# A change to a kernel

A Trainium2 kernel in raw Bass. Each change is traced through the code before it is run; then its result is given, and at the end why.

## The inputs

From the reference program:

~~~python
D_MODEL = 1024
BATCH = 1
SEQ = 256
DEPTH = 2
N_HEADS = 16
N_KV_GROUPS = 2
HEADS_PER_GROUP = N_HEADS // N_KV_GROUPS
HEAD_DIM = 64
N_KV_PARTS = 6
N_BRANCH = 3
L_CMP = 32
STRIDE_CMP = 16
L_SLC = 64
N_SEL = 16
WINDOW = 512
Q_CHUNK = 64
CONV_WIDTH = 31
FFN_HIDDEN = -(-(8 * D_MODEL) // (3 * 256)) * 256
EPS = 1e-6
NEG = -1e30
FORCE = 1e9
DEPTH_2 = 1
N_MEM = 256
D_MIX = D_MODEL
ML_HEADS = 4
ML_DH = D_MIX // 2 // ML_HEADS
ML_W = ML_HEADS * ML_DH
ML_CHUNK = 64
CONV_W = 4
FX_HEADS = 8
FX_DH = (D_MIX - ML_W) // FX_HEADS
FX_W = FX_HEADS * FX_DH
Q_BLOCK = 128
X_HEADS = 4
X_DH = D_MODEL // X_HEADS
D_FF = 4 * D_MODEL
IN_SIZES = (2 * ML_W, ML_W, ML_W, ML_HEADS, ML_HEADS, FX_W, FX_W, FX_W, FX_HEADS)
IN_COLS = 4 * ML_W + 2 * ML_HEADS + 3 * FX_W + FX_HEADS
_drawn_inputs = setup_inputs
def setup_inputs(seed=0):
    out = dict(first_inputs(seed))
    for name, value in second_inputs(seed + 1).items():
        if name != "x":
            out[name + "_2"] = value
    return out
def setup_inputs(seed=0):
    import zlib
    import numpy as np
    out = dict(_drawn_inputs(seed))
    spreads = {}
    factors = {'a_ln_b': 3.12,
     'cmp_pos_k': 8.0,
     'b_norm': 4.921,
     'ml_conv_b_2': 8.0,
     'ml_b_i_2': 64.0,
     'ml_b_f_2': 34.936,
     'fx_b_f_2': 26.168,
     'ln_x_2': 5.077,
     'ln_mem_2': 3.583}
    for name, (base, spread) in spreads.items():
        noise = np.random.default_rng([zlib.crc32(name.encode()), seed]).standard_normal(out[name].shape)
        drawn = base * np.exp(spread * noise) if base else spread * noise
        out[name] = __import__('jax').numpy.asarray(drawn.astype(out[name].dtype))
    for name, factor in factors.items():
        out[name] = (out[name] * factor).astype(out[name].dtype)
    return out
~~~

## The kernel

This version passes the check below. Parts that the changes do not touch are left out, as marked.

~~~python
from contextlib import ExitStack
import concourse.bass as bass
from concourse import mybir
F32 = mybir.dt.float32
F32R = mybir.dt.float32r
ACT = mybir.ActivationFunctionType
ALU = mybir.AluOpType
AX = mybir.AxisListType
P = 128
S, D = 256, 1024
TT = S // P
KT = D // P
# ... lines 13 to 18 left out
HEADS, GROUPS, DH = 16, 2, 64
# ... lines 20 to 33 left out
CONV, FFN0, NSA, FFN1, MEM, MID, IN2, CROSS, FF, LAST = range(10)
def build_kernel(nc, a, out):
# ... lines 36 to 41 left out
    with ctx:
# ... lines 43 to 52 left out
        xn_both = sb("xn", [P, 2, KT, S], F32R)
        xn = xn_both[:, 0, :, :], xn_both[:, 1, :, :]
# ... lines 55 to 68 left out
        vecT = sb("vecT", [P, P])
# ... lines 70 to 102 left out
        bank = [ctx.enter_context(nc.psum_tensor(f"bank{i}", [P, 512], F32)) for i in range(8)]
# ... lines 104 to 175 left out
        xn_hi = sem("xn_hi")
# ... lines 177 to 206 left out
        xn_ready = sem("xn_ready")
# ... lines 208 to 293 left out
        def chunk(stage, parts, by=None, to_split=True, cols=SLOT):
# ... lines 295 to 297 left out
            freed.append(by or (slots_used, 1 + sum(sm is slots_used for sm, _ in freed)))
# ... lines 299 to 331 left out
        def ffn_chunks(which, acc):
            stage, w, down = f"ffn{which}", a["ffn_w_in"][which], a["ffn_w_out"][which]
# ... lines 334 to 371 left out
        for c in range(4):
            wide("xq", a["w_xq_2"][0], 256 * c, 256, (q_done, 5 + c + 1))
        residual("xo", a["w_xo_2"][0], 20)
        for g in range(17):
            if g < 16:
                wide("ff_in", a["w_ff1_2"][0], 256 * g, 256, (up_done, UP0["ff"] + g + 1))
            if g:
                tall("ff_out", a["w_ff2_2"][0], 2 * g - 2, 28, D_FF // P)
        nth = [sum(is_split[:c]) for c in range(len(chunks))]
        of_split = [c for c in range(len(chunks)) if is_split[c]]
        def loads_through(c):
            return 16 * sum(len(chunks[i]) for i in range(c % RAWS, c + 1, RAWS))
        def lo_count(c):
            return split_lo, nth[c] + 1
        def splitter(emit):
            at = [0]
            def through(c):
                while at[0] <= min(c, len(chunks) - 1):
                    if is_split[at[0]]:
                        emit(at[0], nth[at[0]])
                    at[0] += 1
            return through
        stage_before = {FFN0: "pw2", NSA: "ffn0_out", FFN1: "b_out", MID: "ffn1_out", CROSS: "out2",
                        FF: "xo", LAST: "ff_out"}
        def last_before(k):
            return chunk_of[stage_before[k]][-1]
        turning = [CONV, FFN0, NSA, FFN1, IN2, MEM, CROSS, FF]
        gains = {CONV: [("a_norm", 0)], FFN0: [("ffn_norm", 0)], NSA: [("kv_norm", 0), ("b_norm", 0)],
                 FFN1: [("ffn_norm", 8)], IN2: [("ln1_2", 0)], MEM: [("ln_mem_2", 0)],
                 CROSS: [("ln_x_2", 0)], FF: [("ln2_2", 0)]}
# ... lines 402 to 408 stand in the diff
            if k == LAST:
                return [(t, c) for t in range(TT) for c in range(2)]
            return [(t, c) for c in range(2) for t in range(TT)]
        h_before, n = {}, 0
        for k in h_order:
            h_before[k] = n
            n += TT if k == IN2 else 2 * TT
        def h_part(k, t, c):
            return h_before[k] + ends(k).index((t, c)) + 1
        def h_count(k, t):
            return h_before[k] + t + 1 if k == IN2 else h_part(k, t, 1)
        diag_order = [FFN0, NSA, FFN1, IN2]
        r_order = [FFN0, NSA, FFN1, IN2]
        added = {FFN0: FFN0, NSA: NSA, FFN1: FFN1, IN2: MID, CROSS: CROSS, FF: FF}
        def acc_bank(k, t, c):
            return 2 * t if k == FFN1 and c == 0 else 4 + 2 * t + c
        def tok(t):
            return slice(P * t, P * t + P)
        block = ctx.enter_context(nc.Block())
        vec_loads, tap_loads, pos_loads = [], [], []
        for name, rows in VECS:
            s = a[name]
            vec_loads.append((vecs[col[name]:col[name] + rows, :],
                              s.rearrange("(k p) -> k p", p=P) if len(s.shape) == 1 else
                              s.rearrange("a (k p) -> (a k) p", p=P)))
        for rows in (slice(0, 16), slice(16, TAPS)):
            tap_loads.append((taps[rows, :], a["a_dw_w"][0][rows, :]))
        tap_loads.append((taps[TAPS:TAPS + TAPS2, :], a["ml_conv_w_2"][0]))
        for b, name in enumerate(("cmp_pos_k", "cmp_pos_v")):
            for g in range(2):
# ... lines 439 to 481 left out
        def _(pool):
# ... lines 483 to 537 left out
            root(NSA)
# ... lines 539 to 562 left out
        def _(sc):
# ... lines 564 to 567 left out
            def split(c, m):
# ... lines 569 to 571 left out
                n = used_cols[c]
                nc.scalar.activation(split_slot[m % SPLITS][0][:, 0:n], raw[c % RAWS][:, 0:n],
                                     ACT.Copy).then_inc(split_hi, 1)
            through = splitter(split)
            def square(k, src, t, ready):
                sc.wait_ge(*ready)
                nc.scalar.activation(scaled[:, t, :], src[:, t, :], ACT.Square, scale=D ** -0.5,
                                     accum_out=ssq[:, TT * k + t:TT * k + t + 1]).then_inc(ss_ready, 1)
            def h_square(k, t):
                square(k, h, t, (h_ready, h_count(k, t)))
            def diagonals_of(k):
                before = diag_order.index(k) - 1
                if before >= 0:
                    last = diag_order[before]
                    sc.wait_ge(*((r_turned, r_order.index(last) + 1) if last in r_order else (turned, 4)))
                for t in range(TT):
                    if k == IN2:
                        sc.wait_ge(rr_ready, 1)
                        scale = rr[:, t:t + 1]
                    else:
                        sc.wait_ge(rstd_ready, TT * k + t + 1)
                        scale = rstd[:, TT * k + t:TT * k + t + 1]
                    nc.scalar.activation(root_diag[:, t, :], ident[:, :], ACT.Copy,
                                         scale=scale).then_inc(root_diag_ready, 1)
            def take_hi(k, which=0, ns=range(4)):
                name, off = gains[k][which]
                for n in ns:
                    if which == 0:
                        sc.wait_ge(turned, 4 * turning.index(k) + n + 1)
                    if k == MEM:
# ... lines 602 to 610 stand in the diff
                take_hi(k, ns=(0, 1))
                through(last + 2)
                h_square(added[k], 0)
                take_hi(k, ns=(2, 3))
                h_square(added[k], 1)
                through(last + 3)
            for t in range(TT):
                square(CONV, h, t, (x_loaded[t], 16))
                sc.wait_ge(ss_ready, TT * CONV + t + 1)
                nc.scalar.activation(msq[:, TT * CONV + t:TT * CONV + t + 1], ssq[:, TT * CONV + t:TT * CONV + t + 1],
                                     ACT.Sqrt, bias=eps_col[:, :]).then_inc(first_root, 1)
            for dst, src in tap_loads:
                sc.dma_start(dst, src).then_inc(taps_loaded, 16)
            through(0)
            sc.wait_ge(pre_copied, 1)
            take_hi(CONV, ns=(0, 1))
            through(1)
            take_hi(CONV, ns=(2, 3))
            for dst, src in pos_loads:
                sc.dma_start(dst, src).then_inc(pos_loaded, 16)
            def conv_evac(n):
                ft = CONV_PE[n]
                sc.wait_ge(quad_done, n + 1)
                nc.scalar.activation(v[:, ft, :], bank[4 + n % 4][:, 0:S], ACT.Identity,
                                     bias=vecT[:, col["a_dw_b"] + ft:col["a_dw_b"] + ft + 1]
                                     ).then_inc(conv_out, 1)
            def square_about_pivot(j):
                sc.wait_ge(centred, j + 1)
                part = u[:, SQUARES[j], PAD:PAD + S]
                nc.scalar.activation(part, part, ACT.Square).then_inc(squared, 1)
# ... lines 641 to 648 left out
            for ft in range(KT):
# ... lines 650 to 657 left out
                nc.scalar.activation(softf[:, S * (ft % 4):S * (ft % 4) + S],
                                     bank[FIRST_BANK[ft][1] if ft < 2 else ft % 4][:, S:2 * S], ACT.Sigmoid,
                                     bias=vecT[:, col["a_pw1_b"] + 8 + ft:col["a_pw1_b"] + 9 + ft]
# ... lines 661 to 668 left out
            for t in range(TT):
                sc.wait_ge(quad_done, 6 + t)
                nc.scalar.activation(v[:, 7, tok(t)], bank[LAST_BANK[t]][:, tok(t)], ACT.Identity,
                                     bias=vecT[:, col["a_dw_b"] + 7:col["a_dw_b"] + 8]).then_inc(conv_out, 1)
# ... lines 673 to 681 left out
            for t in range(TT):
                for ft in range(KT):
# ... lines 684 to 686 left out
                    nc.scalar.activation(v[:, ft, tok(t)], v[:, ft, tok(t)], ACT.Silu,
                                         bias=vecT[:, col["a_ln_b"] + ft:col["a_ln_b"] + ft + 1],
                                         scale=vecT[:, col["a_ln_g"] + ft:col["a_ln_g"] + ft + 1]
                                         ).then_inc(silu_ready, 1)
                    if first or ft % 2:
                        part = (slice(None), slice(ft if first else ft - 1, ft + 1), tok(t))
                        sc.wait_ge(silu_ready, n + 1)
                        nc.scalar.activation(xn[0][part], v[part], ACT.Copy).then_inc(silu_hi, 1)
            def ffn_act(which, between=None):
                stage = f"ffn{which}"
                def copy_gate(ft):
                    b = slice(S * (ft % 4), S * (ft % 4) + S)
                    sc.wait_ge(first_tile, WIDE0[stage] // 2 + ft + 1)
                    nc.scalar.activation(softf[:, b], bank[2 * (ft % 2)][:, 0:S], ACT.Copy).then_inc(half_copied, 1)
                def copy_up(ft):
                    b = slice(S * (ft % 4), S * (ft % 4) + S)
                    sc.wait_ge(up_done, UP0[stage] + ft + 1)
                    if ft >= 4:
                        sc.wait_ge(ffa_ready, FT * which + ft - 3)
                    nc.scalar.activation(ptf[:, b], bank[2 * (ft % 2) + 1][:, 0:S], ACT.Copy).then_inc(half_copied, 1)
                def silu(ft):
                    b = slice(S * (ft % 4), S * (ft % 4) + S)
                    sc.wait_ge(gate_scaled, FT * which + ft + 1)
                    nc.scalar.activation(softf[:, b], softf[:, b], ACT.Silu).then_inc(gate_act, 1)
                def hidden_hi(ft):
# ... lines 712 to 715 left out
                    nc.scalar.activation(ffa[0][:, ft % 4, :], ptf[:, b], ACT.Copy).then_inc(ffa_hi, 1)
# ... lines 717 to 738 left out
            boundary(NSA)
            diagonals_of(NSA)
            def nsa_exp(i):
                s = scores_of(i)
                sc.wait_ge(shifted, i + 1)
                for n, piece in enumerate(NSA_PIECES):
                    x = nc.scalar.activation(s[:, piece], s[:, piece], ACT.Exp, scale=-1.0,
# ... lines 746 to 748 left out
            def cmp_exps(g):
                sc.wait_ge(cmp_shifted, g + 1)
                part = cmp_s[:, :, P * g:P * g + P]
                nc.scalar.activation(part, part, ACT.Exp, scale=DH ** -0.5).then_inc(cmp_exp, 1)
            sc.wait_ge(kv_done, 3)
            take_hi(NSA, 1)
            through(chunk_of["q"][0])
            sc.wait_ge(q_done, 1)
            nc.scalar.activation(gates_f, bank[4][0:48, 0:S], ACT.Copy).then_inc(gates_copied, 1)
# ... lines 758 to 767 left out
            for b in range(4):
                if b == 1:
                    sc.wait_ge(gates_turned, 1)
                    for t in range(TT):
                        x = nc.scalar.activation(gates[:, t, :], bank[4][:, S + 48 * t:S + 48 * t + 48], ACT.Sigmoid,
                                                 scale=rstd[:, TT * NSA + t:TT * NSA + t + 1])
# ... lines 774 to 779 left out
                if b == 0:
                    sc.wait_ge(phi_done, 3)
                    for e in range(2):
                        d = slice(DH * e, DH * e + DH)
                        nc.scalar.activation(cmp_k[d, :, e, 0:NCMP], bank[7][d, 64:64 + GROUPS * NCMP]
                                             .rearrange("p (g n) -> p g n", g=GROUPS), ACT.Copy)
                    nc.scalar.activation(cmp_v[:, :, :], bank[7][:, S:2 * S].rearrange("p (g c) -> p g c", g=GROUPS),
                                         ACT.Copy).then_inc(kv_act, 1)
            def nsa_evac(i):
# ... lines 789 to 792 left out
                if i in CMP_TURN:
                    nc.scalar.activation(cmp_t[:, CMP_TURN.index(i), P:S], bank[5][:, 384:512], ACT.Copy)
                if i % 2 == 0:
                    nc.scalar.activation(dst[:, 0:384], bank[4][:, 0:384], ACT.Copy).then_inc(pt_first, 1)
                nc.scalar.activation(dst[:, 384:768], bank[5][:, 0:384], ACT.Copy).then_inc(pt_second, 1)
            def out_hi(pv, dst, src):
                sc.wait_ge(pv_done, pv)
                nc.scalar.activation(dst, src, ACT.Copy).then_inc(o_hi, 1)
            nsa_exp(2)
            for p in range(HEADS // 2):
# ... lines 803 to 807 left out
                if p:
                    out_hi(2 * p, xn[0][:, p - 1, :], bank[6 + (p - 1) % 2][:, 0:S])
# ... lines 810 to 814 left out
            out_hi(HEADS, xn[0][:, HEADS // 2 - 1, :], bank[7][:, 0:S])
# ... lines 816 to 842 left out
            for t in range(TT):
                nc.scalar.activation(mlo[:, t, :], bank[6 + t][:, :], ACT.Sigmoid,
                                     scale=rr[:, t:t + 1]).then_inc(mlo_ready, 1)
# ... lines 846 to 854 left out
            def memory_evac(b):
# ... lines 856 to 858 left out
                nc.scalar.activation(dst, bank[XKV_BANK[b]][:, :], ACT.Copy).then_inc(xkv_act, 1)
# ... lines 860 to 877 left out
            def fx_exp(i):
                n, s = HEADS + i, soft[:, i % 3, :]
                sc.wait_ge(shifted, n + 1)
                nc.scalar.activation(s[:, 0:P], s[:, 0:P], ACT.Exp, scale=-1.0, bias=nmax[:, i % 2, 0:1],
                                     accum_out=rsum[:, i % 2, 0:1])
                nc.scalar.activation(s[:, P:3 * P], s[:, P:3 * P], ACT.Exp, scale=-1.0,
                                     bias=nmax[:, i % 2, 1:2],
                                     accum_out=rsum[:, i % 2, 1:2]).then_inc(exp_done, 1)
            def fx_evac(i):
# ... lines 887 to 892 left out
                nc.scalar.activation(fx_weights(i), bank[6 + i % 2][:, 0:3 * P],
                                     ACT.Copy).then_inc(pt_second, 1)
# ... lines 895 to 897 left out
            for i in range(FXH):
                fx_evac(i)
                if i == FXH - 1:
                    for t in range(TT):
                        sc.wait_ge(ml_turned, t + 1)
                        nc.scalar.activation(xn[0][:, 0:MLH, tok(t)], bank[2 * t][:, :].rearrange("p (h c) -> p h c", h=MLH),
                                             ACT.Copy).then_inc(o_hi, 1)
# ... lines 905 to 917 left out
            def x_exp(i):
                n = HEADS + FXH + i
                sc.wait_ge(shifted, n + 1)
                for t in range(TT):
                    x = nc.scalar.activation(soft[:, i % 2, S * t:S * t + S], bank[4 + i % 2][:, S * t:S * t + S],
                                             ACT.Exp, scale=rx[:, t:t + 1], bias=nmax[:, i % 2, 2 + t:3 + t],
                                             accum_out=rsum[:, i % 2, t:t + 1])
                x.then_inc(exp_done, 1)
            for b in range(4):
# ... lines 927 to 931 left out
                if b == 0:
                    nc.scalar.activation(qTf[:, 0:S], bank[0][:, 0:S], ACT.Copy)
                    x = nc.scalar.activation(qTf[:, S:2 * S], bank[7][:, S:2 * S], ACT.Copy)
                else:
                    x = nc.scalar.activation(qTf[:, 512 * b:512 * b + 512], bank[b][:, :], ACT.Copy)
                x.then_inc(q_ready, 1)
            def x_evac(i):
# ... lines 939 to 942 left out
                nc.scalar.activation(pt[:, i % 2, 0:512], bank[6 + i % 2][:, :], ACT.Copy).then_inc(pt_second, 1)
            def x_out_hi(i):
                out_hi(HEADS + FXH + i + 1, xn[0][:, 2 * i:2 * i + 2, :].rearrange("p f t -> p (f t)"), bank[i][:, :])
# ... lines 946 to 953 left out
            for g in range(D_FF // S):
                through(chunk_of["ff_in"][g] + 2)
                n = UP0["ff"] + g
                for j in range(2):
# ... lines 958 to 962 left out
                    nc.scalar.activation(softf[:, at:at + S], bank[2 * (g % 2) + j][:, 0:S], ACT.Copy).then_inc(half_copied, 1)
# ... lines 964 to 966 left out
                nc.scalar.activation(ffa[0][:, 2 * (g % 2):2 * (g % 2) + 2, :].rearrange("p f t -> p (f t)"),
                                     ptf[:, 512 * (g % 4):512 * (g % 4) + 512], ACT.Copy).then_inc(ffa_hi, 1)
            through(last_before(LAST) + 2)
            nc.scalar.activation(msq[:, 22:23], eps_col[:, :], ACT.Sqrt)
            def last_square(t, part, at, dst):
                sc.wait_ge(h_ready, at)
                nc.scalar.activation(ptf[:, 1024 * t + part.start:1024 * t + part.stop], h[:, t, part], ACT.Square,
                                     scale=D ** -0.5, accum_out=dst).then_inc(ss_ready, 1)
# ... lines 975 to 978 left out
            sc.wait_ge(rstd_ready, c + 1)
            nc.scalar.activation(scaled[:, 0, 0:512], scaled[:, 0, 0:512], ACT.Copy, scale=rstd[:, c:c + 1]
                                 ).then_inc(out_act, 1)
            last_square(1, slice(512, D), h_part(LAST, 1, 1), ssq[:, c + 2:c + 3])
            sc.wait_ge(ss_ready, c + 3)
            sc.wait_ge(last_sum, 1)
            nc.scalar.activation(msq[:, c + 2:c + 3], ssq[:, c + 2:c + 3], ACT.Sqrt, bias=msq[:, c + 1:c + 2]
                                 ).then_inc(last_root, 1)
            sc.wait_ge(gained, 2)
            sc.wait_ge(rstd_ready, c + 2)
            nc.scalar.activation(scaled[:, 1, 0:512], scaled[:, 1, 0:512], ACT.Copy, scale=rstd[:, c + 1:c + 2]
                                 ).then_inc(out_act, 1)
            sc.wait_ge(out_act, 2)
            sc.dma_start(out[0].rearrange("(t p) n -> p t n", p=P)[:, 1, 0:512], scaled[:, 1, 0:512]
                         ).then_inc(out_stored, 16)
        @block.vector
        def _(ve):
            links = [0]
            def link(x):
                links[0] += 1
                x.then_inc(dve_link, 1)
                ve.wait_ge(dve_link, links[0])
            def less_hi(dst, src, hi):
                return nc.vector.tensor_tensor(dst, src, hi.bitcast(F32), ALU.subtract)
            def split(c, m):
                ve.wait_ge(split_hi, m + 1)
                n, (hi, lo) = used_cols[c], split_slot[m % SPLITS]
                less_hi(lo[:, 0:n], raw[c % RAWS][:, 0:n], hi[:, 0:n]).then_inc(split_lo, 1)
            through = splitter(split)
# ... lines 1008 to 1021 stand in the diff
                if scale is None:
                    x = nc.vector.tensor_tensor(part, part, acc, ALU.add)
                else:
                    x = nc.vector.scalar_tensor_tensor(out=part, in0=acc, scalar=scale[:, t:t + 1], in1=part,
                                                       op0=ALU.mult, op1=ALU.add)
                x.then_inc(h_ready, 1)
            def boundary(k, of=None):
                a = added[k]
                last, scale = last_before(a), None
                if of is None:
                    add(a, 0, 0)
                    add(a, 1, 0)
                    through(last + 1)
                    take(k, ns=(0, 1))
                    if k == FFN0:
                        add_bias(1)
                    through(last + 2)
                    if k == FFN0:
                        ve.wait_ge(bias_added, 2 * TT)
                    add(a, 0, 1)
                    add(a, 1, 1)
                else:
                    scale = rstd[:, TT * of:TT * of + TT]
                    through(last + 1)
                    add(a, 0, 0, scale)
                    add(a, 1, 0, scale)
                    add(a, 0, 1, scale)
                    take(k, ns=(0, 1))
                    add(a, 1, 1, scale)
                take(k, ns=(2, 3))
# ... lines 1052 to 1061 left out
            for t in range(TT):
                ve.wait_ge(first_root, t + 1)
                nc.vector.reciprocal(rstd[:, TT * CONV + t:TT * CONV + t + 1],
                                     msq[:, TT * CONV + t:TT * CONV + t + 1]).then_inc(rstd_ready, 1)
                ve.wait_ge(rstd_ready, TT * CONV + t + 1)
                nc.vector.tensor_scalar(scaled[:, t, :], h[:, t, :], rstd[:, TT * CONV + t:TT * CONV + t + 1], None,
                                        ALU.mult).then_inc(x_scaled, 1)
            ve.wait_ge(pre_turned, 1)
            nc.vector.tensor_copy(vecT[:, 0:FIRST_VECS], bank[4][:, 0:FIRST_VECS]).then_inc(pre_copied, 1)
            ve.wait_ge(pre_copied, 1)
            through(0)
            take(CONV, ns=(0, 1))
            through(1)
            take(CONV, ns=(2, 3))
            def glu_pw1(ft):
# ... lines 1077 to 1079 left out
                nc.vector.scalar_tensor_tensor(
                    out=u[:, ft, PAD:PAD + S], in0=bank[ft % 4][:, 0:S], scalar=vecT[:, b:b + 1],
# ... lines 1082 to 1084 left out
            link(nc.vector.tensor_copy(vecT[:, FIRST_VECS:P], bank[4][:, FIRST_VECS:P]))
            both = vecT[:, col["ln1_2"]:col["ln1_2"] + KT]
            nc.vector.tensor_tensor(both, both, vecT[:, col["final_norm"]:col["final_norm"] + KT], ALU.mult)
# ... lines 1088 to 1107 left out
            def about_pivot(j):
# ... lines 1109 to 1113 left out
                nc.vector.tensor_tensor(part, v[:, SQUARES[j], :], pivot.unsqueeze(1).broadcast_to(
                    [P, len(range(KT)[SQUARES[j]]), S]), ALU.subtract).then_inc(centred, 1)
# ... lines 1116 to 1118 left out
            for j in range(TAPS):
# ... lines 1120 to 1132 left out
                for ft in CONV_DVE:
                    tap, dst, src = tapT[:, ft, j:j + 1], v[:, ft, :], u[:, ft, j:j + S]
                    b = col["a_dw_b"] + ft
                    if j == 0:
                        ve.wait_ge(glu_done, ft + 1)
                        x = nc.vector.tensor_scalar(dst, src, tap, vecT[:, b:b + 1], ALU.mult, ALU.add)
# ... lines 1139 to 1161 left out
            def last_about_pivot(t):
                ve.wait_ge(conv_out, 6 + t)
                ve.wait_ge(u_stored[5], 16)
                nc.vector.tensor_tensor(u[:, 7, PAD + P * t:PAD + P * t + P], v[:, 7, tok(t)], pivot[:, tok(t)],
                                        ALU.subtract).then_inc(centred, 1)
# ... lines 1167 to 1171 left out
            def centre(g, t):
                part = v[:, 2 * g:2 * g + 2, tok(t)]
                link(nc.vector.tensor_tensor(part, part, mean[:, tok(t)].unsqueeze(1).broadcast_to([P, 2, P]),
                                             ALU.subtract))
# ... lines 1176 to 1183 left out
            link(nc.vector.tensor_tensor(ln_rstd, bank[1][:, 0:S], offset, ALU.subtract))
# ... lines 1185 to 1188 left out
            def normalise(g, t):
                tiles = [slice(2 * g, 2 * g + 2)] if g or t else [slice(0, 1), slice(1, 2)]
                for fts in tiles:
                    part = v[:, fts, tok(t)]
                    scale = ln_rstd[:, tok(t)].unsqueeze(1).broadcast_to([P, fts.stop - fts.start, P])
                    nc.vector.tensor_tensor(part, part, scale, ALU.mult).then_inc(normed, 1)
            def silu_low(g, t):
                tiles = [slice(2 * g, 2 * g + 2)] if g or t else [slice(0, 1), slice(1, 2)]
                for fts in tiles:
                    part = (slice(None), fts, tok(t))
                    ve.wait_ge(silu_hi, NORMED[t][fts.stop - 1])
                    less_hi(xn[1][part], v[part], xn[0][part]).then_inc(silu_lo, 1)
# ... lines 1201 to 1234 left out
            def glu(which, between=None):
                stage = f"ffn{which}"
# ... lines 1237 to 1246 left out
                def hidden(ft):
# ... lines 1248 to 1253 left out
                    ve.wait_ge(ffa_hi, FT * which + ft + 1)
                    less_hi(ffa[1][:, ft % 4, :], ptf[:, b], ffa[0][:, ft % 4, :]).then_inc(ffa_ready, 1)
                for ft in range(FT):
# ... lines 1257 to 1261 left out
                    if ft == 1:
                        copy_rows((FFN0, FFN1)[which])
# ... lines 1264 to 1274 left out
            boundary(NSA, of=FFN0)
            ve.wait_ge(kv_done, 1)
            copy_rows(NSA)
# ... lines 1278 to 1293 left out
            take(NSA, 1)
# ... lines 1295 to 1303 left out
            for t in range(TT):
                nc.vector.tensor_scalar(vtok[:, t, :, :].rearrange("p b c -> p (b c)"), bank[6][:, S * t:S * t + S],
                                        rstd[:, TT * NSA + t:TT * NSA + t + 1], None, ALU.mult).then_inc(kv_dve, 1)
# ... lines 1307 to 1319 left out
            def nsa_shift(i):
# ... lines 1321 to 1324 left out
                for n, piece in enumerate(NSA_PIECES):
# ... lines 1326 to 1330 left out
                    x = nc.vector.tensor_tensor_reduce(out=scores_of(i)[:, piece], in0=src, in1=bias,
                                                       scale=-DH ** -0.5, scalar=3e38, op0=ALU.add, op1=ALU.min,
# ... lines 1333 to 1353 left out
            def nsa_out(ft):
                ve.wait_ge(o_hi, ft + 1)
                less_hi(xn[1][:, ft, :], bank[6 + ft % 2][:, 0:S], xn[0][:, ft, :]).then_inc(o_ready, 1)
# ... lines 1357 to 1359 left out
            def cmp_shift(g):
# ... lines 1361 to 1369 left out
                nc.vector.tensor_tensor(s, s, top.unsqueeze(3).broadcast_to([P, TT, 8, 16]),
                                        ALU.subtract).then_inc(cmp_shifted, 1)
# ... lines 1372 to 1424 left out
            for group in range(2):
# ... lines 1426 to 1436 left out
                for j in range(TAPS2):
                    for f in range(4):
# ... lines 1439 to 1441 left out
                        if j == 0:
                            b = col["ml_conv_b_2"] + ft
                            x = nc.vector.tensor_scalar(v[:, ft, :], src, tap, vecT[:, b:b + 1], ALU.mult, ALU.add)
# ... lines 1445 to 1497 left out
            link(nc.vector.scalar_tensor_tensor(out=row[:, 4:6, :], in0=row[:, 4:6, :], scalar=1.0,
                                                in1=row[:, 2:4, :], op0=ALU.subtract, op1=ALU.subtract))
            link(nc.vector.tensor_tensor(row[:, 6:8, :], row[:, 6:8, :], row[:, 4:6, :], ALU.subtract))
            link(nc.vector.scalar_tensor_tensor(out=row[:, 2:4, :], in0=row[:, 0:2, :], scalar=0.0,
                                                in1=row[:, 6:8, :], op0=ALU.min, op1=ALU.subtract))
# ... lines 1503 to 1508 left out
            link(nc.vector.scalar_tensor_tensor(out=row[:, 1, :], in0=row[:, 1, :], scalar=gate_bias[:, 2:3],
                                                in1=row[:, 5, :], op0=ALU.add, op1=ALU.subtract))
            link(nc.vector.tensor_tensor_scan(row[:, 6, :], one, row[:, 1, :], 0.0, ALU.mult, ALU.max))
            nc.vector.tensor_scalar(row[:, 7, :], row[:, 6, :], -1.0, None, ALU.mult)
            nc.vector.scalar_tensor_tensor(out=row[:, 2, :], in0=row[:, 5, :], scalar=-1.0, in1=row[:, 6, :],
                                           op0=ALU.mult, op1=ALU.subtract).then_inc(rows_done, 1)
# ... lines 1515 to 1522 left out
            nc.vector.tensor_tensor(term[64:64 + FXH, :], row[:, 3, :], row[:, 4, :],
                                    ALU.subtract).then_inc(term_part, 1)
# ... lines 1525 to 1555 left out
            def fx_shift(i):
# ... lines 1557 to 1561 left out
                nc.vector.tensor_tensor_reduce(out=s[:, 0:P], in0=b[:, 0:P], in1=causal[:, 0:P],
                                               scale=-DH ** -0.5, scalar=3e38, op0=ALU.add, op1=ALU.min,
                                               accum_out=nmax[:, i % 2, 0:1])
                nc.vector.tensor_tensor_reduce(out=s[:, P:3 * P], in0=b[:, P:3 * P], in1=causal[:, P:3 * P],
                                               scale=-DH ** -0.5, scalar=3e38, op0=ALU.add, op1=ALU.min,
# ... lines 1567 to 1606 left out
            for i in range(FXH):
# ... lines 1608 to 1618 left out
                if i == FXH - 1:
                    for t in range(TT):
                        ve.wait_ge(o_hi, HEADS // 2 + FXH // 2 + t)
                        less_hi(xn[1][:, 0:MLH, tok(t)], bank[2 * t][:, :].rearrange("p (h c) -> p h c", h=MLH),
                                xn[0][:, 0:MLH, tok(t)]).then_inc(ml_ready, 1)
# ... lines 1624 to 1644 left out
            def x_out(i):
                ve.wait_ge(o_hi, HEADS // 2 + FXH // 2 + TT + i + 1)
                less_hi(xn[1][:, 2 * i:2 * i + 2, :].rearrange("p f t -> p (f t)"), bank[i][:, :],
                        xn[0][:, 2 * i:2 * i + 2, :].rearrange("p f t -> p (f t)")).then_inc(o_ready, 1)
# ... lines 1649 to 1703 left out
        def _(te):
# ... lines 1705 to 1717 left out
            def mm3(dst, left, right, start, stop):
                mm(dst, left[0], right[0], start=start, stop=False)
                mm(dst, left[0], right[1], start=False, stop=False)
                return mm(dst, left[1], right[0], start=False, stop=stop)
            def part(pair, *index):
                return [x[index] for x in pair]
            ALL = slice(None)
            def turn_memory():
                for t in range(TT):
                    te.wait_ge(mem_scaled, t + 1)
                    for kt in range(KT):
                        x = nc.tensor.transpose(bank[kt // 2][:, S * (kt % 2) + P * t:S * (kt % 2) + P * t + P],
                                                memraw[:, t, P * kt:P * kt + P], ident[:, :])
                        if t == TT - 1 and kt % 2:
                            x.then_inc(turned, 1)
            def turn_half(k, half):
                for t in range(TT):
                    te.wait_ge(h_ready, h_part(added[k], t, half))
                    for kt in range(4 * half, 4 * half + 4):
                        x = nc.tensor.transpose(bank[kt // 2][:, S * (kt % 2) + P * t:S * (kt % 2) + P * t + P],
                                                h[:, t, P * kt:P * kt + P], ident[:, :])
                        if t == TT - 1 and kt % 2:
                            x.then_inc(turned, 1)
            def scale_rows(k):
                te.wait_ge(root_diag_ready, TT * diag_order.index(k) + TT)
                for t in range(TT):
                    x = mm(bank[7][:, P * t:P * t + P], ones[:, :], root_diag[:, t, :], start=True, stop=True)
                x.then_inc(r_turned, 1)
            def first_pair(k, stage, b):
                c, w = weights(stage, 0, KT)
# ... lines 1748 to 1755 stand in the diff
                            turn_half(k, 1)
# ... lines 1757 to 1772 stand in the diff
                        x = mm(bank[b][:, 0:S], lo, xn[0][:, kt, :], start=False, stop=False)
                    else:
                        mm(bank[b][:, 0:S], lo, xn[0][:, kt, :], start=False, stop=False)
                        x = mm(whole, hi, xn_both[:, :, kt, :], start=False, stop=kt == KT - 1)
                return x
            def wide_pair(stage, n, b, before=None):
                c, w = weights(stage, n, KT)
                if before:
                    te.wait_ge(*before)
                both_halves(b, w, 0).then_inc(first_tile, 1)
                used(c, both_halves(b + 1, w, P))
            def first_wide_pair(k, stage):
                c, w = weights(stage, 0, KT)
                both_halves(0, w, 0, range(4), xn_before[k])
                turn_half(k, 1)
                both_halves(1, w, P, range(4))
                both_halves(0, w, 0, range(4, KT), xn_before[k]).then_inc(first_tile, 1)
                used(c, both_halves(1, w, P, range(4, KT)))
            def tokens(dst, w, cols, t, k0=0, k1=KT, ready=None, left=None):
                for kt in range(k0, k1):
                    if ready:
                        te.wait_ge(*ready(kt))
                    x = mm3(dst, part(left, ALL, kt - k0, tok(t)) if left else part(xn, ALL, kt, tok(t)),
                            part(w, ALL, kt - k0, cols),
                            kt == 0, kt == KT - 1)
                return x
            def feature_pair(stage, n, b, before=None, ready=None):
                c, w = weights(stage, n, KT)
                if before:
                    te.wait_ge(*before)
                for j in range(2):
                    x = features(bank[b][:, S * j:S * j + S], w, P * j, ready if j == 0 else None)
# ... lines 1805 to 1814 left out
            def first_quarter(t, c, w, k0=0, k1=4):
                te.wait_ge(shifted, HEADS)
                x = tokens(bank[acc_bank(FFN1, t, 0)][:, :], part(w, ALL, slice(k0, k1), ALL), ALL, t, k0, k1,
                           ready=lambda kt: (o_ready, kt + 1))
                if t and k1 == 4:
                    used(c, x)
            def residual_product(stage, following, ready=None, heads_in=None):
                for col_half in range(2):
                    for half in range(2):
# ... lines 1824 to 1826 left out
                        for t in range(TT):
                            dst = bank[acc_bank(following, t, col_half)][:, :]
                            x = tokens(dst, w, ALL, t, 4 * half, 4 * half + 4,
                                       ready=ready if col_half == 0 and t == 0 else None,
# ... lines 1831 to 1837 left out
            def down(stage, g, count, ready, following):
                c, w = weights(stage, g, 2)
                te.wait_ge(ffa_ready, ready)
# ... lines 1841 to 1857 left out
            def turn_rows(src, ready, between=None):
                for t in range(TT):
                    if t and between:
                        between()
                    te.wait_ge(ready, t + 1)
# ... lines 1863 to 1870 left out
                nc.tensor.transpose(bank[4][:, 0:P], vecs, ident[:, :])
                te.wait_ge(taps_loaded, 16 * len(tap_loads))
                m = TAPS + TAPS2
                for k in range(KT):
                    x = nc.tensor.transpose(bank[5][:, m * k:m * k + m], taps[:, P * k:P * k + P], ident[0:m, 0:m])
                x.then_inc(pre_turned, 1)
            def turn_positions():
                te.wait_ge(pos_loaded, 16 * len(pos_loads))
                for b in range(2):
                    x = nc.tensor.transpose(bank[6][:, 32 * b:32 * b + 32], pos[:, P * b:P * b + P], ident[0:32, 0:32])
                x.then_inc(pre_turned, 1)
            def turn_quads():
                te.wait_ge(pre_copied, 2)
                for q in range(NQ):
                    for g in range(NQ):
                        x = mm(bank[7][QUAD * g:QUAD * g + QUAD, KT * ROUNDS * q:KT * ROUNDS * q + KT * ROUNDS],
                               ident[:, QUAD * q:QUAD * q + QUAD], tapT[:, :, g:g + 4 * ROUNDS:4],
                               start=True, stop=True)
                x.then_inc(quad_taps_turned, 1)
            def keep_awake(b, count):
                for _ in range(count):
                    nc.tensor.transpose(bank[b][:, 0:P], ident[:, :], ident[:, :])
            def turn_vecs_awake():
                keep_awake(6, 3)
                turn_first_vecs()
            keep_awake(6, 28)
            turn_rows(scaled, x_scaled, turn_vecs_awake)
            keep_awake(6, 11)
            for ft in range(2):
                for half in range(2):
# ... lines 1901 to 1908 stand in the diff
                if ft == 0:
                    turn_taps()
            turn_quads()
            def conv(n):
                slot = n % RING
                te.wait_ge(quad_built, n + 1)
                if n == 2:
                    te.wait_ge(pre_copied, 3)
                te.wait_ge(quad_loaded[slot], 16 * NQ * (n // RING + 1))
                if n >= 4:
                    te.wait_ge(conv_out, n - 3)
                for j in range(ROUNDS):
                    for q in range(NQ):
                        x = mm(bank[4 + n % 4][QUAD * q:QUAD * q + QUAD, 0:S], quad_w[:, slot, q, j, :],
                               quad_u[:, slot, q, 4 * j:4 * j + S], start=j == 0, stop=j == ROUNDS - 1)
                x.then_inc(quad_done, 1)
            for ft in range(2, KT):
                feature_pair("pw1", ft - 2, ft % 4, (glu_done, ft - 3) if ft >= 4 else None)
                if ft == 2:
                    te.wait_ge(gate_act, 2)
                    turn_positions()
                if 4 <= ft < 7:
                    conv(ft - 4)
            def sum_over(b, tile, start, stop):
                return mm(bank[b][:, 0:S], mean_w[:, :], tile, start=start, stop=stop)
            te.wait_ge(consts_built, 9)
            te.wait_ge(glu_done, 5)
            for n, ft in enumerate(PIVOT):
                te.wait_ge(conv_out, n + 1)
                x = sum_over(0, v[:, ft, :], n == 0, ft == PIVOT[-1])
# ... lines 1939 to 1970 left out
            def conv_product():
                parts = [weights("pw2", 0, 4)]
                for t in range(TT):
                    for half in range(2):
# ... lines 1975 to 1977 left out
                        for q in range(4):
                            kt = 4 * half + q
                            te.wait_ge(silu_lo, NORMED[t][kt])
                            x = mm3(bank[acc_bank(FFN0, t, 0)][:, :], part(xn, ALL, kt, tok(t)), part(w, ALL, q, ALL),
# ... lines 1982 to 1996 left out
            def ffn(k, which, following):
                stage = f"ffn{which}"
                first_wide_pair(k, stage + "_in")
                for g in range(FC + 1):
# ... lines 2001 to 2007 left out
                    if g:
                        down(stage + "_out", g - 1, FT, FT * which + 2 * g, following)
            ffn(FFN0, 0, NSA)
            first_pair(NSA, "kv", 4)
            feature_pair("kv", 1, 5)
            scale_rows(NSA)
            c, w = weights("kv", 2, KT)
            for t in range(TT):
                x = tokens(bank[6][:, S * t:S * t + S], w, ALL, t)
            used(c, x)
            def phi(b):
                te.wait_ge(window_ready, 8 * b + 8)
                c, w = weights("phi", b, 1)
                w = w[:, 0:16 * DH].rearrange("p (m e) -> p m e", e=DH)
                for m in range(16):
                    x = mm(bank[7][0:DH, 2 * NCMP * b:2 * NCMP * b + 2 * NCMP], w[:, m, :],
                           window[:, b, m, :, :].rearrange("p g n -> p (g n)"), start=m == 0, stop=m == 15)
                used(c, x)
            lanes = [slice(0, DH), slice(DH, P)]
            def nsa_score(p):
                if p:
                    te.wait_ge(shifted, 2 * p)
                g = p // (HEADS // GROUPS // 2)
                for e in range(2):
                    mm(bank[e][:, 0:2 * P], qT[lanes[e], p, 0:P], k2[lanes[e], g, :, 0:P], start=True, stop=True)
                for e in range(2):
                    mm(bank[2 + e][:, :], qT[lanes[e], p, P:S], k2[lanes[e], g, :, :].rearrange("p b k -> p (b k)"),
                       start=True, stop=True).then_inc(score_done, 1)
            phi(0)
            phi(1)
            def cmp_scores(g):
                te.wait_ge(q_ready, 2 * g + 2)
                for p in range(4 * g, 4 * g + 4):
                    for t in range(TT):
                        at = P * t + 32 * (p % 4)
                        x = mm(bank[6 + g][:, at:at + 32], qT[:, p, tok(t)],
                               cmp_k[:, g, :, :].rearrange("p e n -> p (e n)"), start=True, stop=True)
# ... lines 2045 to 2052 stand in the diff
            for b in range(4):
                if b == 3:
                    te.wait_ge(q_ready, 2)
                    te.wait_ge(kv_act, 2)
                    te.wait_ge(kv_dve, 6)
                    nsa_score(0)
                    cmp_scores(0)
                if b == 2:
                    te.wait_ge(gates_done, 1)
                if b < 3:
                    feature_pair("q", b, Q_BANK[b])
                else:
                    c, w = weights("q", b, KT)
                    features(bank[Q_BANK[b]][:, 0:S], w, 0)
                    nsa_score(1)
                    used(c, features(bank[Q_BANK[b]][:, S:2 * S], w, P))
                if b == 0:
                    te.wait_ge(gates_copied, 1)
                    for t in range(TT):
                        x = nc.tensor.transpose(bank[4][:, S + 48 * t:S + 48 * t + 48], gates_f[:, tok(t)],
                                                ident[0:48, 0:48])
                    x.then_inc(gates_turned, 1)
                    te.wait_ge(kv_act, 1)
                    te.wait_ge(kv_dve, 4)
                    te.wait_ge(small_loaded, 16 * 5)
                    for e in range(2):
                        mm(bank[7][DH * e:DH * e + DH, 64:64 + GROUPS * NCMP], phi2[:, 0, :], hid[:, 0, :],
                           start=True, stop=True)
                    for g in range(GROUPS):
                        for e in range(2):
# ... lines 2083 to 2139 left out
            residual_product("b_out", FFN1, ready=lambda kt: (o_ready, kt + 1))
# ... lines 2141 to 2157 left out
            for kt in range(KT):
                x = mm3(bank[7][0:ROWS, 0:S], part(w, ALL, kt, slice(0, ROWS)), part(xn, ALL, kt, ALL),
# ... lines 2160 to 2163 left out
            for b in range(3):
                feature_pair("xkv_k", b, XKV_BANK[b], ready=xn_before[MEM] if b == 0 else None)
# ... lines 2166 to 2282 left out
            residual_product("out2", CROSS, ready=lambda kt: (ml_ready, TT) if kt < MLH else (o_ready, HEADS // 2 + kt - 3),
# ... lines 2284 to 2327 left out
            residual_product("xo", FF, ready=lambda kt: (o_ready, HEADS // 2 + FXH // 2 + kt // 2 + 1))
# ... lines 2329 to 2352 left out
~~~

## The check

Each version is built for the chip and then run in the instruction-level simulator with its race detector on. The run must end, and the outputs must be finite and agree with the reference within bounds. A version can fail by a data race, a semaphore race, a deadlock, NaN or inf, wrong values, a read of memory that it has not written, or a refusal by the build. The simulator fills memory that was never written with NaN and refuses most reads of bytes that still belong to an earlier tile.

## Change 1, to the kernel above

~~~diff
--- before.py
+++ after.py
@@ -402,7 +402,7 @@
         xn_before, n = {}, 0
         for k in turning:
             xn_before[k] = n
-            n += 4 * len(gains[k])
+            n += KT * len(gains[k])
         h_order = [FFN0, NSA, FFN1, MID, IN2, CROSS, FF, LAST]
         residuals = [FFN0, NSA, FFN1, MID, CROSS, FF, LAST]
         def ends(k):
@@ -602,9 +602,8 @@
                         sc.wait_ge(*((rows_read, n + 1) if n < 3 else (in2_done, 12)))
                     for kt in (2 * n, 2 * n + 1):
                         g = col[name] + off + kt
-                        x = nc.scalar.activation(xn[0][:, kt, :], bank[n][:, S * (kt % 2):S * (kt % 2) + S], ACT.Copy,
-                                                 scale=vecT[:, g:g + 1])
-                    x.then_inc(xn_hi, 1)
+                        nc.scalar.activation(xn[0][:, kt, :], bank[n][:, S * (kt % 2):S * (kt % 2) + S], ACT.Copy,
+                                             scale=vecT[:, g:g + 1]).then_inc(xn_hi, 1)
             def boundary(k):
                 last = last_before(added[k])
                 through(last + (2 if k in (NSA, IN2) else 1))
@@ -1008,14 +1007,13 @@
             def take(k, which=0, ns=range(4)):
                 name, off = gains[k][which]
                 for n in ns:
-                    ve.wait_ge(xn_hi, xn_before[k] + 4 * which + n + 1)
                     for kt in (2 * n, 2 * n + 1):
+                        ve.wait_ge(xn_hi, xn_before[k] + KT * which + kt + 1)
                         g = col[name] + off + kt
-                        x = nc.vector.scalar_tensor_tensor(
+                        nc.vector.scalar_tensor_tensor(
                             out=xn[1][:, kt, :], in0=bank[n][:, S * (kt % 2):S * (kt % 2) + S],
                             scalar=vecT[:, g:g + 1], in1=xn[0][:, kt, :].bitcast(F32),
-                            op0=ALU.mult, op1=ALU.subtract)
-                    x.then_inc(xn_ready, 1)
+                            op0=ALU.mult, op1=ALU.subtract).then_inc(xn_ready, 1)
             def add(k, t, c, scale=None):
                 ve.wait_ge(acc_done, 4 * residuals.index(k) + ends(k).index((t, c)) + 1)
                 part, acc = h[:, t, 512 * c:512 * c + 512], bank[acc_bank(k, t, c)][:, :]
@@ -1748,8 +1746,8 @@
                 for half in range(2):
                     for j in range(2):
                         for kt in range(4 * half, 4 * half + 4):
-                            if j == 0 and kt % 2 == 0:
-                                te.wait_ge(xn_ready, xn_before[k] + kt // 2 + 1)
+                            if j == 0:
+                                te.wait_ge(xn_ready, xn_before[k] + kt + 1)
                             x = mm3(bank[(b, 7)[j]][:, S * j:S * j + S], part(w, ALL, kt, slice(P * j, P * j + P)),
                                     part(xn, ALL, kt, ALL), kt == 0, kt == KT - 1)
                         if half == j == 0:
@@ -1757,16 +1755,16 @@
                 used(c, x)
             def features(dst, w, c0, ready=None):
                 for kt in range(KT):
-                    if ready is not None and kt % 2 == 0:
-                        te.wait_ge(xn_ready, ready + kt // 2 + 1)
+                    if ready is not None:
+                        te.wait_ge(xn_ready, ready + kt + 1)
                     x = mm3(dst, part(w, ALL, kt, slice(c0, c0 + P)), part(xn, ALL, kt, ALL),
                             kt == 0, kt == KT - 1)
                 return x
             def both_halves(b, w, c0, kts=range(KT), ready=None):
                 whole = bank[b][:, :].rearrange("p (e t) -> p e t", e=2)
                 for kt in kts:
-                    if ready is not None and kt % 2 == 0:
-                        te.wait_ge(xn_ready, ready + kt // 2 + 1)
+                    if ready is not None:
+                        te.wait_ge(xn_ready, ready + kt + 1)
                     hi, lo = part(w, ALL, kt, slice(c0, c0 + P))
                     if kt == 0:
                         mm(whole, hi, xn_both[:, :, kt, :], start=True, stop=False)
@@ -1901,8 +1899,8 @@
                     c, w = weights("pw1_first", 2 * ft + half, 4)
                     for j in range(2):
                         for kt in range(4 * half, 4 * half + 4):
-                            if ft == 0 and j == 0 and kt % 2 == 0:
-                                te.wait_ge(xn_ready, xn_before[CONV] + kt // 2 + 1)
+                            if ft == 0 and j == 0:
+                                te.wait_ge(xn_ready, xn_before[CONV] + kt + 1)
                             x = mm3(bank[FIRST_BANK[ft][j]][:, S * j:S * j + S], part(w, ALL, kt % 4, slice(P * j, P * j + P)),
                                     part(xn, ALL, kt, ALL), kt == 0, kt == KT - 1)
                     used(c, x)
@@ -2045,8 +2043,7 @@
                 x.then_inc(cmp_score, 1)
             c, w = weights("gates", 0, KT)
             for kt in range(KT):
-                if kt % 2 == 0:
-                    te.wait_ge(xn_ready, xn_before[NSA] + 4 + kt // 2 + 1)
+                te.wait_ge(xn_ready, xn_before[NSA] + KT + kt + 1)
                 x = mm3(bank[4][0:48, 0:S], part(w, ALL, kt, slice(0, 48)), part(xn, ALL, kt, ALL),
                         kt == 0, kt == KT - 1)
             used(c, x)
~~~

### Trace

1. The hunks in order.
 - `xn_before`: each entry of `turning` now adds `KT * len(gains[k])` (8 per gain) in place of 4.
 - `take_hi` (ScalarE): each of the two activations per bank `n` raises `xn_hi`; it reads `bank[n]` and writes `xn[0][:, kt, :]`.
 - `take` (VectorE): the wait on `xn_hi` and the increment of `xn_ready` are now per `kt`; it reads `bank[n]` and `xn[0]` and writes `xn[1]`.
 - `first_pair` (TensorE): waits on `xn_ready` per `kt`; writes `bank[b]` and `bank[7]`.
 - `features` and `both_halves`: waits per `kt`; they write `dst` and the whole of `bank[b]`.
 - The `pw1_first` loop: waits per `kt`; writes `FIRST_BANK` banks.
 - The gates loop: waits at `xn_before[NSA] + KT + kt + 1`; writes `bank[4][0:48, 0:S]`.

2. Count of `xn_before`. `turning` is CONV, FFN0, NSA, FFN1, IN2, MEM, CROSS, FF. With KT = 8 the values are CONV 0, FFN0 8, NSA 16 (two gains), FFN1 32, IN2 40, MEM 48, CROSS 56, FF 64, total 72. ScalarE gives 8 `xn_hi` increments per gain and VectorE 8 `xn_ready` increments per gain, so the producers match the bases. FFN0, `kt` = 0: VectorE waits for `xn_hi` 9, which is the first activation of that stage. `kt` = 7: 16, the last. The second gain of NSA begins at 16 + 8 + 1 = 25 on both semaphores. The gates loop waits 25 to 32, which agrees. The printed counts close without a deadlock. Any other wait on these two semaphores in left-out lines cannot be checked.

3. `xn[0]` to `xn[1]` data. For `kt` = 1, VectorE reads `xn[0][:, 1, :]` after `xn_hi` reaches base + 2, raised by the activation that wrote it. ScalarE is strict FIFO, and the increment is attached to the producing instruction. The SBUF side closes.

4. PSUM reads in `take_hi` and `take`. Can the two engines now be on one bank together? For n = 0 ScalarE reads `bank[0][:, 0:S]` for `kt` = 0, raises `xn_hi`, then reads `bank[0][:, S:2*S]` for `kt` = 1. VectorE is released by the first increment and reads `bank[0][:, 0:S]`. Formerly the increment followed the second activation, so ScalarE had finished with `bank[0]` before VectorE began. Now nothing orders the second activation against the first `scalar_tensor_tensor`. The Trainium skill's page on PSUM says that a ScalarE read together with a VectorE read of one bank and quadrant raises a collision, even at disjoint columns. This is possible in every `take`, beginning with CONV. Whether the race detector reports a read against a read is not shown, so the next steps look for a write.

5. `both_halves` in `first_wide_pair`. Does TensorE write a bank whose turned data is not yet all taken? `turn_half(k, 0)` puts tile `kt` in `bank[kt // 2][:, S * (kt % 2) + ...]`, so `bank[0]` holds `kt` = 0 in columns 0 to 255 and `kt` = 1 in columns 256 to 511. Then `both_halves(0, w, 0, range(4), xn_before[k])` runs with b = 0. For `ffn(FFN0, 0, NSA)` the base is 8. At `kt` = 0 the wait is `te.wait_ge(xn_ready, ready + kt + 1)`, that is 9. Count 9 comes from the `take` of `kt` = 0 alone. The next instruction is `mm(whole, hi, xn_both[:, :, kt, :], start=True, stop=False)`, where `whole` is `bank[b][:, :]` viewed as `[P, 2, 256]`: all 512 columns of `bank[0]`.

6. Is the read for `kt` = 1 ordered ahead of that write? VectorE reads `bank[0][:, S:2*S]` for `kt` = 1 in the instruction after the one that raised `xn_ready` to 9, and raises it to 10 only when done. TensorE waits for 10 only at its own `kt` = 1, after the first product has written the bank. ScalarE's `kt` = 1 read of the same columns is not covered either, since 9 needs only `xn_hi` 9. In the earlier code the wait at `kt` = 0 was met after both tiles were taken, which covered the entire bank. Nothing between the wait and `mm` in `both_halves` restores that order; `weights` at the head of `first_wide_pair` deals with the weight chunk, and its body is left out. A lucky delay there would not order this read against this write, since both `take` calls for n = 0 run after the turning that TensorE itself must have issued.

7. Does later work in `first_wide_pair` have the same defect? The first `both_halves` reaches `kt` = 3 with a wait of 12, so tiles 0 to 3 are taken and banks 0 and 1 are free before `both_halves(1, w, P, range(4))` writes `bank[1]`. `turn_half(k, 1)` writes banks 2 and 3 and does not depend on these counts. The last calls continue in banks 0 and 1. Only the first product into `bank[0]` is uncovered. FFN1 runs the same function with base 32 if it is called through `ffn`; that call is left out.

8. The other consumers. `first_pair(NSA, "kv", 4)` writes banks 4 and 7, which hold no turned tiles, and waits 17 to 24 one per tile; each product reads only `xn` tile `kt`, so the data order closes. The gates loop writes `bank[4]`, also outside banks 0 to 3, and waits 25 to 32. The `pw1_first` loop uses `FIRST_BANK` and the `xkv_k` loop uses `XKV_BANK`, both in left-out lines, so their overlap with banks 0 to 3 is not settled here.

9. Shapes and legality. No operand, dtype or buffer changes; the additional increments ride on compute instructions. Nothing grows in SBUF or PSUM, and the waits remain reachable from the printed producers, so a refusal or a deadlock has no printed cause.

10. Weighing. Strongest is the unordered TensorE write of all of `bank[0]` at FFN0 `kt` = 0 against the VectorE read (and ScalarE read) of `bank[0][:, 256:512]` for `kt` = 1. The missing order exists on every schedule, and on timing the product is likely to land while or before VectorE reads. The shared-bank reads of ScalarE and VectorE in CONV come sooner and fall in the same class. Wrong values would be a consequence, but the race detector is expected to speak first. The forecast is a data race on a PSUM bank.

Verdict before the run: it fails with a data race (chance of passing: 3 in 100).

### Result

The version failed with a data race.

~~~text
PsumBankConflict: PSUM bank conflict (core 0): DVE READ(bank0) and the earlier Activation READ(bank0) both use PSUM bank 0, partitions 0-31, and nothing orders them: the earlier instruction is Activation instruction #16 and engine DVE is only synchronized with Activation instructions through #15.
Prior Instruction I-718 : ACT Activation out=[dt.float32r@xn_set+256:[[4096, 128], [1, 256]]] in=[dt.float32@bank0_set+256:[[512, 128], [1, 256]], 0, dt.float32@vecT_set+1:[[128, 128], [1, 1]], 0] func=ActivationFunctionType.Copy  update:S[xn_hi]++1
Current Instruction I-2361 : DVE TensorScalarPtr wait:S[xn_hi]>=1 out=[dt.float32r@xn_set+2048:[[4096, 128], [1, 256]]] in=[dt.float32@bank0_set:[[512, 128], [1, 256]], dt.float32@vecT_set:[[128, 128], [1, 1]], dt.float32@xn_set:[[4096, 128], [1, 256]]] op0=AluOpType.mult reverse0=False op1=AluOpType.subtract reverse1=False apply_transpose=False is_tensor_scalar_addr=False is_scalar_tensor_tensor=True is_tensor_tensor_scan=False negate_second_output=False  update:S[xn_ready]++1
~~~

## Trying a fix

Step 4 found it: Activation #16 is `take_hi`'s `kt` = 1 read of bank0 at +256; DVE, released by `xn_hi` >= 1, reads bank0. VectorE must wait per bank. TensorE products opening bank 0 need both tiles taken too (step 6, `first_pair`, `features`, `pw1_first`).

~~~diff
--- before.py
+++ after.py
@@ -1008,6 +1008,6 @@
                 name, off = gains[k][which]
                 for n in ns:
+                    ve.wait_ge(xn_hi, xn_before[k] + KT * which + 2 * n + 2)
                     for kt in (2 * n, 2 * n + 1):
-                        ve.wait_ge(xn_hi, xn_before[k] + KT * which + kt + 1)
                         g = col[name] + off + kt
                         nc.vector.scalar_tensor_tensor(
@@ -1748,5 +1748,5 @@
                         for kt in range(4 * half, 4 * half + 4):
                             if j == 0:
-                                te.wait_ge(xn_ready, xn_before[k] + kt + 1)
+                                te.wait_ge(xn_ready, xn_before[k] + max(kt, 1) + 1)
                             x = mm3(bank[(b, 7)[j]][:, S * j:S * j + S], part(w, ALL, kt, slice(P * j, P * j + P)),
                                     part(xn, ALL, kt, ALL), kt == 0, kt == KT - 1)
@@ -1757,5 +1757,5 @@
                 for kt in range(KT):
                     if ready is not None:
-                        te.wait_ge(xn_ready, ready + kt + 1)
+                        te.wait_ge(xn_ready, ready + max(kt, 1) + 1)
                     x = mm3(dst, part(w, ALL, kt, slice(c0, c0 + P)), part(xn, ALL, kt, ALL),
                             kt == 0, kt == KT - 1)
@@ -1765,5 +1765,5 @@
                 for kt in kts:
                     if ready is not None:
-                        te.wait_ge(xn_ready, ready + kt + 1)
+                        te.wait_ge(xn_ready, ready + max(kt, 1) + 1)
                     hi, lo = part(w, ALL, kt, slice(c0, c0 + P))
                     if kt == 0:
@@ -1901,5 +1901,5 @@
                         for kt in range(4 * half, 4 * half + 4):
                             if ft == 0 and j == 0:
-                                te.wait_ge(xn_ready, xn_before[CONV] + kt + 1)
+                                te.wait_ge(xn_ready, xn_before[CONV] + max(kt, 1) + 1)
                             x = mm3(bank[FIRST_BANK[ft][j]][:, S * j:S * j + S], part(w, ALL, kt % 4, slice(P * j, P * j + P)),
                                     part(xn, ALL, kt, ALL), kt == 0, kt == KT - 1)
~~~

VectorE now starts a bank only after both ScalarE reads, and a product that may open bank 0 waits for both of its tiles. The later waits stay per tile, and each gain still makes 8 increments on both semaphores, so no new deadlock is visible. The CROSS copies from `bank[0]` and `bank[7]` make `first_pair` on bank 0 likely. The remaining risk is a left-out wait still using the old counts. Chance of passing: 87 in 100.

The patched version passed the check.

The run confirms the repair as a whole; no run tested the TensorE hunks alone, nor the patched version on a chip. The patch cures the fault by real order and gives up ScalarE's and VectorE's overlap within one bank. The `first_pair` hunk makes `first_pair(NSA, "kv", 4)` wait for a second tile that banks 4 and 7 do not need. For `features` (`XKV_BANK`) and CROSS it rests on left-out lines.

## Why change 1 failed

The deciding rule is that two engines may not be on one PSUM bank and quadrant with no order between them, even when both only read and the columns are disjoint. The message enforces it, and the Trainium skill's PSUM page states it. Before the change a single increment of `xn_hi` followed both activations, and one of `xn_ready` followed both VectorE reads, so each wait covered a whole bank.

A chip would be harmed too when the accesses overlap: the PSUM page measured ScalarE-read with VectorE-read as raising `PSUM_COLLISION`, with mostly wrong data. This kernel was not run on one.

The trace in hindsight. Step 4 decided it: it names the exact pair. The result settles its doubt that reporting a read against a read "is not shown": it is reported.

Step 7 is false: "Only the first product into `bank[0]` is uncovered". Two matmuls precede the wait for 10, `mm(whole, hi, ...)` and `x = mm(bank[b][:, 0:S], lo, ...)`.

Step 8 is false in leaving the `pw1_first` overlap "not settled": `glu_pw1` reads `in0=bank[ft % 4][:, 0:S]`, so ft = 0, j = 0 must write bank 0, after a wait of only 1. `XKV_BANK` remains left out.

Step 10 ranks the FFN0 write strongest, though the CONV reads come first. No run reported that write fault, and the patched version lacks it. The counts of steps 2, 5 and 6 recount correctly.

To carry over. When a per-bank semaphore increment is split into one per tile, check each wait against every remaining access by another engine to that 2 KiB PSUM bank in the same 32-partition quadrants, reads at other columns included, and not only against the tile it releases.
